# Hybrid layer: windowed attention with sinks, RWKV-style recurrence, and gated feed-forward

A Trainium2 kernel in Tile, and a series of changes to it. Each change is traced through the code, then its result is given.

The dense phases stream weights in chunks of `[P, D]`, split operands into high and low parts, and project blocks of 512 tokens into DRAM tiles such as `proj_d`. Between those matmuls, `tick` advances generators for attention tiles, low-rank gates and `rwkv` units, each unit but the meta one covering 256 tokens of one head pair in four chunks of 64. Attention steps on turn 0, the oldest of several `rwkv` units on turn 1, the rest on turn 2, and a new unit starts once the youngest has taken `LAG` = 14 steps. Each unit inverts small triangular blocks on GpSimd, passes them through `xt_d` into the shared tile `td`, and updates the state `sd` chunk by chunk. Matmuls are chained in emission order by `InOrder`, and the framework derives every semaphore from the order in which the code emits accesses to a tile.

## The inputs

The reference program's inputs, by name, type and shape:

~~~text
x: float32 [1, 2048, 1024]
meta_tokens: float32 [16, 1024]
norm_mix_g: float32 [1, 1024]
w_in: float32 [1, 1024, 4640]
b_in: float32 [1, 4640]
attn_sinks: float32 [1, 8]
rwkv_mix: float32 [1, 1824]
rwkv_w0: float32 [1, 512]
rwkv_w2: float32 [1, 64, 512]
rwkv_a0: float32 [1, 512]
rwkv_a2: float32 [1, 64, 512]
rwkv_g2: float32 [1, 160, 512]
rwkv_k_k: float32 [1, 512]
rwkv_k_a: float32 [1, 512]
rwkv_r_k: float32 [1, 8, 64]
rwkv_ln_w: float32 [1, 512]
rwkv_ln_b: float32 [1, 512]
w_br_attn: float32 [1, 512, 1024]
w_br_rwkv: float32 [1, 512, 1024]
w_o: float32 [1, 1024, 1024]
norm_ffn_g: float32 [1, 1024]
w_ffn_gate: float32 [1, 1024, 2816]
w_ffn_up: float32 [1, 1024, 2816]
w_ffn_down: float32 [1, 2816, 1024]
norm_final_g: float32 [1024]
~~~

## The kernel

This version passes the check below. Parts that the changes do not touch are left out, as marked.

~~~python
from contextlib import ExitStack
import numpy as np
import concourse.bass as bass
import concourse.tile as tile
from concourse import mybir
from concourse._compat import with_exitstack
F32 = mybir.dt.float32
F32R = mybir.dt.float32r
AF = mybir.ActivationFunctionType
ALU = mybir.AluOpType
AX = mybir.AxisListType
PSUM = bass.MemoryType.PSUM
DRAM = bass.MemoryType.DRAM
P = 128
D = 1024
SEQ = 2048
NM = 16
TB = 512
NB = SEQ // TB
TU = 256
NU = SEQ // TU
CH = 64
KT = D // P
DFF = 2816
NFF = DFF // P
NCH_IN = 37
LORA0 = 6
PAIR0 = 9
ORDER = [6, 7, 8, 9, 10, 11, 4, 5, 0, 1, 2, 3] + list(range(12, 37))
GATE0 = 21
NPROJ = 21
META_CH = range(4, 21)
LAG = 14
WAIT_INV = 9
WAIT_IN = 2
WAIT_NORM = 3
STEP = 4.0
TURNS = 3
NORM_US = 4.0
AHEAD = 4
PIN_AT = 3
C_DEC = float(np.exp(np.float64(-0.5)))
_CC = {}
# ... lines 44 to 48 left out
NCONST = _o
NKEPT = _CC["blk"][0]
_VC = {}
# ... lines 52 to 56 left out
NVEC = _o
@with_exitstack
def layer(ctx, tc, x, meta, w_in, w_br, w_o, w_gate, w_up, w_down, w2a, a2, g2, vecs, sinks, gfin,
          consts, rope, out):
    nc = tc.nc
    V, A, G, S = nc.vector, nc.scalar, nc.gpsimd, nc.sync
    class InOrder:
        last = None
        def __getattr__(self, n):
            f = getattr(nc.tensor, n)
            def g(*p, **k):
                r = f(*p, **k)
                if self.last is not None:
                    tc.add_manual_dep(r.ins, self.last, mybir.DependencyInfo(
                        mybir.DependencyClass.NoSync, mybir.DependencyReason.DATA), reason="order")
                self.last = r.ins.name
                return r
            return g
    T = InOrder()
    def late(r):
        tc.keep_in_program_order(r)
        return r
    pool = lambda name, bufs=1, **k: ctx.enter_context(tc.tile_pool(name=name, bufs=bufs, **k))
# ... lines 80 to 86 left out
    def f32(ap):
        return ap.bitcast(F32)
    proj_d = dp.tile([NPROJ, P, NM + SEQ], F32, name="proj_d")
    gate_d = dp.tile([16, P, SEQ], F32, name="gate_d")
    y_d = dp.tile([8, P, SEQ], F32, name="y_d")
    lt_d = dp.tile([4 * NU + 1, 16, 32, 32], F32, name="lt_d")
    xt_d = dp.tile([4 * NU + 1, 16, 32, 32], F32, name="xt_d")
    cst = cp.tile([P, NKEPT], F32, name="cst")
    A.dma_start(cst[:, 0:P], consts[:, 0:P])
    half = cp.tile([P, 1], F32, name="half")
    V.memset(half, 0.5)
    cc = lambda n: cst[:, _CC[n][0]:_CC[n][1]]
    vec = cp.tile([P, NVEC], F32, name="vec")
    A.dma_start(vec, vecs)
    def vc(n, j, rows=slice(None)):
        return vec[rows, _VC[n][0] + j:_VC[n][0] + j + 1]
    def vr(n):
        return vec[:, _VC[n][0]:_VC[n][1]]
    ident = cc("ident")
    w2t = cp.tile([65, 512], F32, name="w2t")
    a2s = cp.tile([P, 512], F32R, name="a2s")
    g2s = cp.tile([P, 2, 512], F32R, name="g2s")
    g2r = cp.tile([P, 512], F32R, name="g2r")
    blk = cp.tile([P, P], F32R, name="blk")
    snk = cp.tile([P, 8], F32, name="snk")
    def m1_tile(name):
        return dn.tile([P, P], F32, tag="m1", bufs=1, name=name)
    def load_rest():
        for o, i in ((cst[:, P:], consts[:, P:NKEPT]), (w2t, w2a), (snk, sinks.to_broadcast([P, 8]))):
            S.dma_start(o, i)
        def raw(name, *parts):
            t = dn.tile([P, 512], F32, tag="ld", bufs=4, name="raw_" + name)
            for o, i in parts:
                S.dma_start(t[o], i)
            return t
# ... lines 122 to 124 left out
        for w, rows, src in ((a2s, 64, a2), (g2r, 32, g2[128:160])):
            t = raw(w.name, *[(slice(r, r + rows), src) for r in range(0, P, rows)])
            hi = mx.tile([P, 512], F32R, tag="q0", bufs=1, name="hi_" + w.name)
# ... lines 128 to 133 left out
    mhalf = cp.tile([P, 8], F32, name="mhalf")
    V.memset(mhalf, -0.5)
    hb_in = cp.tile([P, 37], F32, name="hb_in")
    V.tensor_scalar(hb_in, vr("b_in"), 0.5, None, op0=ALU.mult)
    omix = cp.tile([P, 15], F32, name="omix")
    V.tensor_scalar(omix, vr("mix"), -1.0, 1.0, op0=ALU.mult, op1=ALU.add)
    nkk = cp.tile([P, 4], F32, name="nkk")
    V.tensor_scalar(nkk, vr("k_k"), -1.0, None, op0=ALU.mult)
    hka = cp.tile([P, 4], F32, name="hka")
    V.tensor_scalar(hka, vr("k_a"), 0.5, None, op0=ALU.mult)
    oka = cp.tile([P, 4], F32, name="oka")
    V.tensor_scalar(oka, vr("k_a"), -0.5, 1.0, op0=ALU.mult, op1=ALU.add)
    ha0 = cp.tile([P, 4], F32, name="ha0")
    V.tensor_scalar(ha0, vr("a0"), 0.5, None, op0=ALU.mult)
    class High:
        def __init__(self, e):
            self.e = e
        def __getattr__(self, n):
            f = getattr(self.e, n)
            def g(*p, **k):
                with tc.high_priority():
                    return f(*p, **k)
            return g
    HA, HV = High(A), High(V)
    def chunk(src, name, pin=False):
        with tc.high_priority():
            raw = dn.tile([P, D], F32, tag="wraw", bufs=2, name=f"wr_{name}")
            r = S.dma_start(raw, src)
            if name == "in_0_%d" % ORDER[0]:
                late(r)
        hi, lo = (dn.tile([P, D], F32R, tag="wsp", bufs=5, name=f"w{q}_{name}") for q in "hl")
        made = HA.activation(hi, raw, AF.Copy), HV.tensor_sub(lo, raw, f32(hi))
        if pin:
            late(made[0]), late(made[1])
        return hi, lo
    def mm3(ps, lh, ll, rh, rl, start, stop):
        T.matmul(ps, lh, rh, start=start, stop=False)
        T.matmul(ps, lh, rl, start=False, stop=False)
        T.matmul(ps, ll, rh, start=False, stop=stop)
    def rstd_half(ss, src, rows, hf, junk):
        HA.activation(junk[:rows, :512], src[:, hf * 512:(hf + 1) * 512], AF.Square, accum_out=ss[:rows, hf:hf + 1])
    def rstd_end(ss, rows):
        HV.tensor_add(ss[:rows, 2:3], ss[:rows, 0:1], ss[:rows, 1:2])
        HV.tensor_scalar(ss[:rows, 2:3], ss[:rows, 2:3], 1.0 / D, 1e-6, op0=ALU.mult, op1=ALU.add)
        G.tensor_tensor(ss[:rows, 3:4], ss[:rows, 2:3], mhalf[:rows, 0:1], op=ALU.pow)
        return ss[:rows, 3:4]
    def junk(name):
        return dn.tile([P, 512], F32, tag="tmp", bufs=2, name=f"jk_{name}")
    def stat(name):
        return dn.tile([P, 4], F32, tag="stat", bufs=8, name=f"ss_{name}")
    def rstd_of(src, rows, name, junk):
        ss = stat(name)
        for hf in range(2):
            rstd_half(ss, src, rows, hf, junk)
        return rstd_end(ss, rows)
    class Acts:
        def __init__(self, rows, gname, name):
            self.rows, self.gname, self.name = rows, gname, name
            self.acts, self.made = [None] * KT, 0
        def make(self, n=1):
            ks = range(self.made, min(self.made + n, KT))
            pts = [psd.tile([P, 512], F32, tag="pd", name=f"pt_{self.name}_{k}") for k in ks]
# ... lines 196 to 200 left out
            for k, pt in zip(ks, pts):
                a = dn.tile([P, 2, 512], F32R, tag="act", bufs=8, name=f"act_{self.name}_{k}")
# ... lines 203 to 206 left out
        def __getitem__(self, k):
            n = min(k + 3, KT) - self.made
            if n > 0:
                self.make(n)
            return self.acts[k]
    um = dn.tile([P, KT, 2, NM], F32R, tag="k4", bufs=4, name="um")
    def meta_norm():
        xm = dn.tile([P, D], F32, tag="k4", bufs=4, name="xm")
        S.dma_start(xm[:NM], meta)
        jk = dn.tile([P, 512], F32, tag="tmp", bufs=2, name="jk_m")
        r = rstd_of(xm[:NM], NM, "m", jk)
        HV.tensor_scalar(xm[:NM], xm[:NM], r, None, op0=ALU.mult)
        pt = psd.tile([P, 512], F32, tag="pd", name="pt_m")
        for k in range(KT):
            T.transpose(pt[:, k * NM:(k + 1) * NM], xm[:NM, k * P:(k + 1) * P], ident[:NM, :NM])
        uf = dn.tile([P, KT, NM], F32, tag="m1", bufs=1, name="uf_m")
# ... lines 223 to 226 left out
    def meta_chunk(ci, w):
        pm = psd.tile([P, 512], F32, tag="pd", name=f"pm_{ci}")
        for k in range(KT):
            c = slice(k * P, (k + 1) * P)
            T.matmul(pm[:2 * NM, :P], um[:, k].rearrange("p q t -> p (q t)"), w[0][:, c], start=k == 0, stop=k == KT - 1)
            T.matmul(pm[:NM, :P], um[:, k, 0], w[1][:, c], start=False, stop=k == KT - 1, skip_group_check=True)
        m1 = m1_tile(f"m1_{ci}")
        HV.tensor_copy(m1[:2 * NM], pm[:2 * NM, :P])
        def rest():
            pq = psd.tile([P, 512], F32, tag="pd", name=f"pq_{ci}")
            T.matmul(pq[:, :NM], m1[:2 * NM], cc("sum16")[:2 * NM], start=True, stop=True)
            m2 = dn.tile([P, NM], F32, tag="m2", bufs=2, name=f"m2_{ci}")
            HV.tensor_scalar(m2, pq[:, :NM], vc("b_in", ci), None, op0=ALU.add)
            S.dma_start(proj_d[ci][:, 0:NM], m2)
            emitted[0].add(ci)
        return rest
    def product(ps, w, acts, after=None, mid=None):
        for k in range(KT):
            c = slice(k * P, (k + 1) * P)
            a = acts[k]
            mm3(ps, w[0][:, c], w[1][:, c], a[:, 0], a[:, 1], k == 0, k == KT - 1)
            if after and k >= AHEAD:
                after.make()
            if mid and k == PIN_AT:
                mid()
            yield 0.65
    def in_chunk(b, ci, u, w, after=None, mid=None):
        ps = psd.tile([P, 512], F32, tag="pd", name=f"pi_{b}_{ci}")
        yield from product(ps, w, u, after, mid)
        o = dn.tile([P, 512], F32, tag="ld", bufs=4, name=f"po_{b}_{ci}")
        if ci < GATE0:
            HA.activation(o, ps, AF.Identity, bias=vc("b_in", ci))
            HA.dma_start(proj_d[ci][:, NM + b * TB:NM + (b + 1) * TB], o)
        else:
            HA.activation(o, ps, AF.Tanh, bias=hb_in[:, ci:ci + 1], scale=0.5)
            HA.dma_start(gate_d[ci - GATE0][:, b * TB:(b + 1) * TB], o)
    nxt = [None]
    emitted = [set() for _ in range(NB)]
    def rows_of(b):
        rows = []
        xa = dn.tile([P, 4, D], F32, tag="h", name=f"x_{b}")
# ... lines 268 to 270 left out
        for t in range(4):
            xt = xa[:, t]
            jk = dn.tile([P, 512], F32, tag="tmp", bufs=2, name=f"jk_{b}_{t}")
# ... lines 274 to 278 left out
    def phase_a(b):
# ... lines 280 to 282 left out
        ws = []
        mid = lambda ci: lambda: ws.append(chunk(w_in[ci], f"in_{b}_{ci}", True))
        for n_, ci in enumerate(ORDER):
            w = ws.pop(0) if ws else chunk(w_in[ci], f"in_{b}_{ci}")
# ... lines 287 to 301 left out
    def add_to_h(h, ms, src, name, last=None):
        ws = {}
        def part(t, hf):
            if hf not in ws:
                ws[hf] = chunk(src[hf], f"{name}_{hf}")
            w = ws[hf]
            c = slice(hf * 512, (hf + 1) * 512)
            ps = psd.tile([P, 512], F32, tag="pd", name=f"ph_{name}_{t}_{hf}")
            q = slice(t * P, (t + 1) * P)
            for k in range(2):
                v = slice(k * 512, (k + 1) * 512)
                mm3(ps, ms[k][:, 0, q], ms[k][:, 1, q], w[0][:, v], w[1][:, v], k == 0, k == 1)
                yield 0.65
            HV.scalar_tensor_tensor(h[:, t, c], ps, 0.5, h[:, t, c], op0=ALU.mult, op1=ALU.add)
# ... lines 316 to 324 left out
    class Ys:
        def __init__(self, b):
            self.b, self.made = b, []
            self.early = [self.load(dn.tile([P, 2, 512], F32, tag="k4", bufs=4, name=f"ye_{k}"), 2 * k, 2)
                          for k in range(4)] if b == 0 else None
        def load(self, t, k, n):
            S.dma_start(t, y_d[k:k + n, :, self.b * TB:(self.b + 1) * TB].rearrange("n p t -> p n t"))
            return t
        def __getitem__(self, k):
            while len(self.made) < KT:
                self.make()
            return self.made[k]
        def make(self):
            k = len(self.made)
            if self.early:
                yl = self.early[k // 2][:, k % 2]
            else:
                yl = self.load(dn.tile([P, 1, 512], F32, tag="ld", bufs=4, name=f"yl_{self.b}_{k}"), k, 1)[:, 0]
            a = dn.tile([P, 2, 512], F32R, tag="act", bufs=8, name=f"ya_{self.b}_{k}")
            HA.activation(a[:, 0], yl, AF.Copy)
            HV.tensor_sub(a[:, 1], yl, f32(a[:, 0]))
            self.made.append(a)
    def split_of(src, name):
        m = dn.tile([P, 2, 512], F32R, tag="k4", bufs=4, name=f"mg_{name}")
        HA.activation(m[:, 0], src, AF.Copy)
        HV.tensor_sub(m[:, 1], src, f32(m[:, 0]))
        return m
    def phase_c(b):
        tk = slice(b * TB, (b + 1) * TB)
        h = dn.tile([P, 4, D], F32, tag="h", name=f"h_{b}")
# ... lines 355 to 358 left out
        for f in range(KT):
            tg = []
            for q in range(2):
                g_ = dn.tile([P, 512], F32, tag="ld", bufs=4, name=f"tg_{b}_{f}_{q}")
# ... lines 363 to 367 left out
            for q in range(2):
                ps = psd.tile([P, 512], F32, tag="pd", name=f"pb_{b}_{f}_{q}")
# ... lines 370 to 375 left out
                mt = dn.tile([P, 512], F32, tag="tmp", bufs=2, name=f"mt_{b}_{f}_{q}")
# ... lines 377 to 384 left out
        def normed(t, hf):
# ... lines 386 to 388 left out
            if hf:
                r = rstd_end(st[t], P)
                if t < 2:
                    xt = dn.tile([P, D], F32, tag="k4", bufs=4, name=f"f_{b}_{t}")
                    rows.append((xt[:, :512], xt[:, 512:]))
                else:
                    rows.append([dn.tile([P, 512], F32, tag="ld", bufs=4, name=f"f_{b}_{t}_{q}") for q in range(2)])
# ... lines 396 to 401 left out
        ws = [chunk(w_gate[0], f"g_{b}_0")]
        mids = [lambda: ws.append(chunk(w_up[0], f"u_{b}_0", True)),
                lambda: ws.append(chunk(w_gate[1], f"g_{b}_1", True))]
        for n in range(NFF):
            pss = []
            for nm, src in (("g", w_gate), ("u", w_up)):
                w = ws.pop(0) if ws else chunk(src[n], f"{nm}_{b}_{n}")
                ps = psd.tile([P, 512], F32, tag="pd", name=f"p{nm}_{b}_{n}")
                yield from product(ps, w, fz, mid=mids.pop(0) if mids else None)
                pss.append(ps)
            th = dn.tile([P, 512], F32, tag="tmp", bufs=2, name=f"th_{b}_{n}")
# ... lines 413 to 419 left out
        gft = dn.tile([P, D], F32, tag="k4", bufs=4, name=f"gft_{b}")
# ... lines 421 to 437 left out
    sd = [cp.tile([P, P], F32, name=f"sd{j}") for j in range(4)]
    for j in range(4):
        G.memset(sd[j], 0.0)
    bkd = cp.tile([P, 2, 4, P], F32, name="bkd")
    vds = [cp.tile([P, 4, P], F32, name=f"vd{q}") for q in range(2)]
    td = cp.tile([P, 4, P], F32, name="td")
    rd = cp.tile([P, P], F32, name="rd")
    ud = cp.tile([P, P], F32, name="ud")
    for t in (bkd, *vds, td, rd):
        G.memset(t, 0.0)
    gmask = cst[:, _CC["gstrict"][0]:_CC["gincl"][1]]
    def shift(o, src, w, mi):
        late(A.activation(o, src[:, 1:w + 1], AF.Copy, scale=omix[:, mi:mi + 1]))
        V.scalar_tensor_tensor(o, src[:, 0:w], vc("mix", mi), o, op0=ALU.mult, op1=ALU.add)
    def load_proj(ci, n, w, c0, name, tag, bufs):
        t = mx.tile([P, n, w + 1], F32, tag=tag, bufs=bufs, name=name)
        if c0 is None:
            G.memset(t, 0.0)
            S.dma_start(t[:, :, w + 1 - NM:w + 1], proj_d[ci:ci + n, :, 0:NM].rearrange("f p t -> p f t"))
        else:
            S.dma_start(t, proj_d[ci:ci + n, :, c0 - 1:c0 + w].rearrange("f p t -> p f t"))
        return t
    loras = {}
    def lora(i):
# ... lines 462 to 465 left out
        lm = mx.tile([P, nf, w], F32R, tag="lm", bufs=1, name=f"lm_{i}")
        dl = mx.tile([P, TU], F32R, tag="dl", bufs=1, name=f"dl_{i}")[:, :w]
        th = mx.tile([65, TU], F32, tag="th", bufs=1, name=f"thl_{i}")
        gh = None if m else mx.tile([P, TU], F32R, tag="gh", bufs=1, name=f"gh_{i}")
        V.memset(th[64:65, :w], 1.0)
        for f in range(nf):
            o = mx.tile([P, TU], F32, tag="tw", bufs=2, name=f"lr_{i}_{f}")[:, :w]
# ... lines 473 to 482 left out
            hi = mx.tile([P, TU], F32R, tag="tl", bufs=2, name=f"hi_{i}_{f}")[:, :w]
# ... lines 484 to 489 left out
            else:
                for q in range(4):
                    r32 = slice(32 * q, 32 * q + 32)
                    if q % 2:
                        V.tensor_sub(lm[r32, 2], o[r32], f32(hi[r32]))
                    else:
                        A.activation(lm[r32, 2], f32(hi[r32]), AF.Copy)
        loras[i] = lm, dl, gh, th
    n = TU // CH
    def rwkv(i, j):
        lm, dl, gh, th = loras[i]
        m = i is None
        uid = 4 * NU if m else 4 * i + j
        nm = f"{i}_{j}"
        t1 = lambda s, b=1: mx.tile([P, TU], F32, tag=s, bufs=b, name=f"{s}_{nm}")
        cv = lambda ap: ap.rearrange("p (c t) -> p c t", t=CH)
        rkv = mx.tile([P, 3, TU], F32, tag="rkv", bufs=1, name=f"rkv_{nm}")
        if m:
            rp = mx.tile([P, 2, 4, CH + 1], F32, tag="ldp", bufs=1, name=f"rp_{nm}")
# ... lines 509 to 531 left out
        pa = psg.tile([P, 512], F32, tag="pg", name=f"pa_{nm}")
        ta, kp = t1("ta"), t1("kp")
        for t in range(2):
            T.matmul(pa[:, 508 + 2 * t:510 + 2 * t], sq[:, t * P:(t + 1) * P], cc("sel2"), start=True, stop=True)
        if m:
            sg = mx.tile([P, 4, P], F32, tag="qr", bufs=1, name=f"sig_{nm}")[:CH]
            for f in range(4):
                T.matmul(pa[:, f * CH:(f + 1) * CH], a2s[:, f * P:(f + 1) * P], lm[:, 0], start=True, stop=False)
                T.matmul(pa[:, f * CH:(f + 1) * CH], a2s[:, f * P:(f + 1) * P], dl, start=False, stop=True)
        else:
            T.matmul(pa[:, :TU], a2s[:, j * P:(j + 1) * P], lm[:, 0], start=True, stop=False)
            T.matmul(pa[:, :TU], a2s[:, j * P:(j + 1) * P], dl, start=False, stop=True)
        pz = psg.tile([P, 512], F32, tag="pg", name=f"pz_{nm}")
        if m:
            for f in range(4):
                T.matmul(pz[:CH, f * P:(f + 1) * P], th[:, :CH], w2t[:, f * P:(f + 1) * P], start=True, stop=True)
        else:
            sg = mx.tile([P, 2, P], F32, tag="pe", bufs=1, name=f"sig_{nm}")
            for t in range(2):
                T.matmul(pz[:, t * P:(t + 1) * P], th[:, t * P:(t + 1) * P], w2t[:, j * P:(j + 1) * P], start=True, stop=True)
        sgf = sg.rearrange("p t f -> p (t f)")
        A.activation(sgf, pz[:sgf.shape[0], :sgf.shape[1]], AF.Tanh, scale=0.5)
        A.activation(sgf, sgf, AF.Identity, scale=0.5, bias=half[:sgf.shape[0]])
        rnb = mx.tile([P, n], F32, tag="rnb", bufs=4, name=f"rnb_{nm}")
# ... lines 556 to 569 left out
        if not m:
            rk = t1("tw", 2)
            V.scalar_tensor_tensor(rk, rm, vc("r_k", j), kp, op0=ALU.mult, op1=ALU.mult)
            rkh = mx.tile([P, TU], F32R, tag="tl", bufs=2, name=f"rkh_{nm}")
            rkl = mx.tile([P, TU], F32R, tag="tw", bufs=2, name=f"rkl_{nm}")
            A.activation(rkh, rk, AF.Copy)
            V.tensor_sub(rkl, rk, f32(rkh))
            pgt = psg.tile([P, 512], F32, tag="pg", name=f"pgt_{nm}")
            jc = slice(j * P, (j + 1) * P)
            mm3(pgt[:, :TU], g2s[:, 0, jc], g2s[:, 1, jc], gh, lm[:, 1], True, False)
            T.matmul(pgt[:, :TU], g2r[:, jc], lm[:, 2], start=False, stop=True)
            gs = t1("gs", 3)
            A.activation(gs, pgt[:, :TU], AF.Copy)
        yield
        yield
        pc = psg.tile([P, 512], F32, tag="pg", name=f"pc_{nm}")
        if m:
            for f in range(4):
                T.matmul(pc[:, 65 * f:65 * f + 65], sg[:, f], cc("tri")[:CH, :65], start=True, stop=True)
        else:
            for t in range(2):
                T.matmul(pc[:, t * 130:(t + 1) * 130], sg[:, t], cc("tri"), start=True, stop=True)
        pcv = pc[:, :65 * n].rearrange("p (c t) -> p c t", t=65)
        pe = mx.tile([P, n, 65], F32, tag="pe", bufs=1, name=f"pe_{nm}")
        A.activation(pe, pcv, AF.Exp)
        pi = mx.tile([P, n, CH], F32, tag="pi", bufs=1, name=f"pi_{nm}")
        A.activation(pi, pcv[:, :, 1:65], AF.Exp, scale=-1.0)
        if not m:
            pbo = psg.tile([P, 512], F32, tag="pg", name=f"pbo_{nm}")
            T.matmul(pbo[:, :TU], blk, rkh, start=True, stop=False)
            T.matmul(pbo[:, :TU], blk, rkl, start=False, stop=True)
            bv = t1("bv", 3)
            V.tensor_mul(bv, vm, pbo[:, :TU])
        tb = t1("tw", 2)
        V.scalar_tensor_tensor(tb, ta, 1.0, kn, op0=ALU.add, op1=ALU.mult)
        ar = mx.tile([P, n, 2, CH], F32, tag="ar", bufs=2, name=f"ar_{nm}")
        V.tensor_mul(ar[:, :, 0], cv(kn), pe[:, :, 0:64])
        for h in range(2):
            hb = slice(64 * h, 64 * h + 64)
            V.tensor_mul(bkd[hb, 0, :, hb], cv(tb)[hb], pi[hb])
            V.tensor_mul(bkd[hb, 1, :, hb], cv(kp)[hb], pi[hb])
        V.tensor_mul(ar[:, :, 1], cv(rm), pe[:, :, 1:65])
        fc = mx.tile([P, n], F32, tag="fc", bufs=4, name=f"fc_{nm}")
        V.tensor_copy(fc, pe[:, :, 64])
        if not m:
            V.tensor_mul(fc[:, 0:n - 1], pe[:, 0:n - 1, 64], pe[:, 1:n, 64])
            pe0 = mx.tile([P, 1], F32, tag="pe0", bufs=4, name=f"pe0_{nm}")
            V.tensor_copy(pe0, pe[:, 0, 64:65])
        yield
        yield
        gt = []
        for x in range(2):
            pg = psg.tile([P, 512], F32, tag="pg", name=f"pg_{nm}_{x}")
            for c in range(n):
                T.matmul(pg[:, c * P:(c + 1) * P], bkd[:, x, c], ar[:, c], start=True, stop=True)
            g = mx.tile([P, n, 2, CH], F32, tag="g", bufs=4, name=f"g_{nm}_{x}")
            pv = pg.rearrange("p (c q t) -> p c q t", q=2, t=CH)
            if x == 0:
                V.tensor_mul(g[:, :, 0], pv[:, :, 0], rnb.unsqueeze(2).to_broadcast([P, n, CH]))
                for h in range(2):
                    for q in range(2):
                        r32, o = slice(64 * h + 32 * q, 64 * h + 32 * q + 32), slice(32 * q, 32 * q + 32)
                        m0 = (2 * q + h) * 4
                        S.dma_start(lt_d[uid, m0:m0 + n].rearrange("c j i -> j c i"), g[r32, :, 0, o])
                V.tensor_mul(g[:, :, 1], pv[:, :, 1], cc("gincl").unsqueeze(1).to_broadcast([P, n, CH]))
            else:
                V.tensor_mul(g.rearrange("p c q t -> p c (q t)"), pg.rearrange("p (c f) -> p c f", f=P),
                             gmask.unsqueeze(1).to_broadcast([P, n, P]))
            gt.append(g)
        gb, gk = gt
        lt = mx.tile([P, 32, 32], F32, tag="lt", bufs=1, name=f"lt_{nm}")
        S.dma_start(lt.rearrange("p j i -> p (j i)"),
                    lt_d[uid].rearrange("m j i -> m (j i)").unsqueeze(0).to_broadcast([8, 16, 1024]))
        xv = mx.tile([P, 4, 32], F32, tag="xv", bufs=1, name=f"xv_{nm}")
        S.dma_start(xv.rearrange("p c i -> p (c i)"), consts[:, slice(*_CC["x0"])])
        for r in range(31):
            n_ = 31 - r
            pr = mx.tile([P, 4, 32], F32, tag="pr", bufs=1, name=f"pr_{nm}_{r}")
            G.tensor_mul(pr[:, :, :n_], xv[:, :, r:r + 1].to_broadcast([P, 4, n_]),
                         lt[:, r, r + 1:].unsqueeze(1).to_broadcast([P, 4, n_]))
            G.tensor_add(xv[:, :, r + 1:], xv[:, :, r + 1:], pr[:, :, :n_])
        yield
        bt = mx.tile([P, 2, n, P], F32, tag="bt", bufs=2, name=f"bt_{nm}")
        vd = vds[(uid + m) % 2]
        for x in range(2):
            pb = psg.tile([P, 512], F32, tag="pg", name=f"pb_{nm}_{x}")
            for c in range(n):
                T.transpose(pb[:, c * P:(c + 1) * P], bkd[:, x, c], ident)
            A.activation(bt[:, x], pb.rearrange("p (c f) -> p c f", f=P), AF.Copy)
            if x == 0:
                yield
        pvv = psg.tile([P, 512], F32, tag="pg", name=f"pvv_{nm}")
        for t in range(2):
            T.transpose(pvv[:, t * P:(t + 1) * P], vm[:, t * P:(t + 1) * P], ident)
        pvt = pvv[:, :2 * P].rearrange("p (t f) -> p t f", f=P)
        for q in range(2):
            for h in range(2):
                hb, qb = slice(64 * h, 64 * h + 64), slice(64 * q, 64 * q + 64)
                if q == h:
                    V.tensor_copy(vd[hb, q::2, hb], pvt[qb, :, hb])
                else:
                    A.activation(vd[hb, q::2, hb], pvt[qb, :, hb], AF.Copy)
        for _ in range(WAIT_INV):
            yield
        S.dma_start(xt_d[uid].rearrange("m (b c) i -> b m (c i)", c=4), xv.rearrange("p c i -> p (c i)"))
        lo, hi = [slice(64 * h, 64 * h + 32) for h in range(2)], [slice(64 * h + 32, 64 * h + 64) for h in range(2)]
        for h in range(2):
            for q, r32 in ((0, lo[h]), (1, hi[h])):
                m0 = (2 * q + h) * 4
                S.dma_start(td[r32, :, r32], xt_d[uid, m0:m0 + 4].rearrange("m j i -> j m i"))
        yield
        tq = mx.tile([P, n, 32], F32, tag="tl", bufs=2, name=f"tq_{nm}")
        for h in range(2):
            late(V.transpose(tq[lo[h]], td[lo[h], :, lo[h]]))
        yield
        pqs = [psg.tile([P, 512], F32, tag="pg", name=f"pq_{nm}_{h}") for h in range(2)]
        for h in range(2):
            for c in range(n):
                T.matmul(pqs[h][hi[h], c * 32:(c + 1) * 32], gb[lo[h], c, 0, 32:64], tq[lo[h], c], start=True, stop=True)
            A.activation(tq[hi[h]], pqs[h][hi[h], :P].rearrange("p (c i) -> p c i", i=32), AF.Copy)
        yield
        pqs = [psg.tile([P, 512], F32, tag="pg", name=f"pq2_{nm}_{h}") for h in range(2)]
        for h in range(2):
            for c in range(n):
                T.matmul(pqs[h][lo[h], c * 32:(c + 1) * 32], tq[hi[h], c], td[hi[h], c, hi[h]], start=True, stop=True)
            A.activation(td[lo[h], :, hi[h]], pqs[h][lo[h], :P].rearrange("p (c i) -> p c i", i=32), AF.Copy)
        if not m:
            V.tensor_scalar(sd[j], sd[j], pe0, None, op0=ALU.mult)
            yt = mx.tile([P, 2, P], F32, tag="yt", bufs=1, name=f"yt_{nm}")
        for c in range(n):
            s = sd[c if m else j]
            ch = psc.tile([P, 512], F32, tag="ch", name=f"ch_{nm}_{c}")
            see, un, new = (ch[:, k * P:(k + 1) * P] for k in range(3))
            more = dict(start=False, stop=True, skip_group_check=True)
            T.matmul(see, gk[:, c].rearrange("p q t -> p (q t)"), vd[:, c], start=True, stop=True)
            T.matmul(see, ar[:, c].rearrange("p q t -> p (q t)"), s, **more)
            for h in range(2):
                hb = slice(64 * h, 64 * h + 64)
                A.activation(rd[hb, hb], see[0:64, hb], AF.Copy)
            sf = mx.tile([P, P], F32, tag="sf", bufs=1, name=f"sf_{nm}_{c}")
            A.activation(sf, s, AF.Copy, scale=fc[:, c:c + 1])
            yield
            T.matmul(un, td[:, c], rd, **more)
            V.tensor_scalar(ud, un, rnb[:, c:c + 1], None, op0=ALU.mult)
            T.matmul(new, bt[:, 1, c], vd[:, c], **more)
            yield
            T.matmul(new, bt[:, 0, c], ud, **more)
            V.scalar_tensor_tensor(s, new, fc[:, c:c + 1], sf, op0=ALU.mult, op1=ALU.add)
            if not m:
                T.matmul(see, gb[:, c].rearrange("p q t -> p (q t)"), ud, **more)
                A.activation(yt[64 * (c % 2):64 * (c % 2) + 64, c // 2], see[64:128], AF.Copy)
            yield
        if m:
            return
        y4 = yt.rearrange("p t (h v) -> p (t h) v", v=64)
        st = mx.tile([P, 4, 4], F32, tag="gst", bufs=2, name=f"gst_{nm}")
        V.tensor_reduce(st[:, 0], y4, axis=AX.X, op=ALU.add)
        V.tensor_scalar(st[:, 0], st[:, 0], -1.0 / 64, None, op0=ALU.mult)
        V.tensor_add(y4, y4, st[:, 0].unsqueeze(2).to_broadcast([P, 4, 64]))
        ysq = mx.tile([P, 4, 64], F32, tag="tl", bufs=2, name=f"ysq_{nm}")
        A.activation(ysq, y4, AF.Square)
        V.tensor_reduce(st[:, 1], ysq, axis=AX.X, op=ALU.add)
        V.tensor_scalar(st[:, 2], st[:, 1], 1.0 / 64, 64e-5, op0=ALU.mult, op1=ALU.add)
        G.tensor_tensor(st[:, 3], st[:, 2], mhalf[:, 0:4], op=ALU.pow)
        V.tensor_mul(y4, y4, st[:, 3].unsqueeze(2).to_broadcast([P, 4, 64]))
        for _ in range(WAIT_NORM):
            yield
        pyt = psg.tile([P, 512], F32, tag="pg", name=f"pyt_{nm}")
        for t in range(2):
            T.transpose(pyt[:, t * P:(t + 1) * P], yt[:, t], ident)
        yf = t1("tl", 2)
        A.activation(yf, pyt[:, :TU], AF.Identity, bias=vc("ln_b", j), scale=vc("ln_w", j))
        G.tensor_add(yf, yf, bv)
        G.tensor_mul(yf, yf, gs)
        S.dma_start(y_d[4 + j][:, i * TU:(i + 1) * TU], yf)
    kw = cp.tile([P, 2, 2, 272], F32R, name="kw")
    MC = slice(P, P + NM)
    def set_keys(k, cols):
        for g in range(2):
            gb = slice(64 * g, 64 * g + 64)
            for d in (gb, slice(64 - 64 * g, 128 - 64 * g)):
                A.activation(kw[d, g, 0, cols], k[gb], AF.Copy)
                V.tensor_sub(kw[d, g, 1, cols], k[gb], f32(kw[gb, g, 0, cols]))
    vzs = [cp.tile([P, 3, 64], F32, name=f"vz{q}") for q in range(2)]
    vm_t = cp.tile([P, P], F32, name="vm_t")
    for t in (*vzs, vm_t):
        G.memset(t, 0.0)
    def roped(o, src, rot, cs, w, name):
        G.tensor_mul(src, src, cs[:, 0])
        G.tensor_mul(rot, rot, cs[:, 1])
        G.tensor_add(o, src, rot)
    def load_rot(t, ci, n, c0, w):
        for q in range(4):
            s = q ^ 1
            S.dma_start(t[32 * q:32 * q + 32], proj_d[ci:ci + n, 32 * s:32 * s + 32, c0:c0 + w].rearrange("f p t -> p f t"))
    def attn_meta():
        cs = mx.tile([P, 2, P], F32, tag="cs", bufs=1, name="csm")[:, :, :NM]
        S.dma_start(cs, rope[:, :, 0:NM])
        k0 = mx.tile([P, 1, P], F32, tag="kl", bufs=1, name="km0")[:, :, :NM]
        k1 = mx.tile([P, 1, P], F32, tag="kr", bufs=1, name="km1")[:, :, :NM]
# ... lines 770 to 773 left out
        vt = mx.tile([P, P], F32, tag="vl", bufs=1, name="vl_m")
# ... lines 775 to 777 left out
        pv = psg.tile([P, 512], F32, tag="pg", name="pv_m")
        T.transpose(pv[:NM, :P], vt[:, :NM], ident)
        v0 = mx.tile([P, P], F32, tag="kr", bufs=1, name="v0_m")[:NM]
# ... lines 781 to 785 left out
    def attn(ti):
# ... lines 787 to 791 left out
        cs = mx.tile([P, 2, P], F32, tag="cs", bufs=1, name=f"cs_{ti}")
        S.dma_start(cs, rope[:, :, c0:c0 + P])
        q = mx.tile([P, 4, P], F32, tag="q", bufs=1, name=f"q_{ti}")
        qr = mx.tile([P, 4, P], F32, tag="qr", bufs=1, name=f"qr_{ti}")
        S.dma_start(q, proj_d[0:4, :, c0:c0 + P].rearrange("f p t -> p f t"))
        load_rot(qr, 0, 4, c0, P)
        kl = mx.tile([P, 1, P], F32, tag="kl", bufs=1, name=f"kl_{ti}")
        kr = mx.tile([P, 1, P], F32, tag="kr", bufs=1, name=f"kr_{ti}")
        S.dma_start(kl, proj_d[4:5, :, c0:c0 + P].rearrange("f p t -> p f t"))
        load_rot(kr, 4, 1, c0, P)
        vt = mx.tile([P, P], F32, tag="vl", bufs=1, name=f"vl_{ti}")
# ... lines 803 to 805 left out
        G.tensor_mul(q, q, b4(0))
        G.tensor_mul(qr, qr, b4(1))
        G.tensor_add(q, q, qr)
        roped(kl[:, 0], kl[:, 0], kr[:, 0], cs, P, ti)
        set_keys(kl[:, 0], own)
        def parts(g):
            gb, ob = slice(64 * g, 64 * g + 64), slice(64 - 64 * g, 128 - 64 * g)
            qs = mx.tile([P, 4, P], F32R, tag="q0", bufs=1, name=f"qs_{ti}_{g}")
            A.activation(qs[gb], q[gb], AF.Copy)
            V.tensor_sub(qs[ob], q[gb], f32(qs[gb]))
            return qs
        qs = parts(0)
        for _ in range(2):
            yield
        pv = psg.tile([P, 512], F32, tag="pg", name=f"pv_{ti}")
        T.transpose(pv[:, :P], vt, ident)
        A.activation(vzs[odd][:, 0::2], pv[:, :P].rearrange("p (g d) -> p g d", g=2), AF.Copy)
        smm = mx.tile([P, 4, 2, NM], F32, tag="kr", bufs=1, name=f"smm_{ti}")
        for g in range(2):
            gb = slice(64 * g, 64 * g + 64)
            nm = f"{ti}_{g}"
            sm = mx.tile([P, 4, 272], F32, tag="sm", bufs=1, name=f"sm_{nm}")
            ms = mx.tile([P, 4, 4], F32, tag="ms", bufs=2, name=f"ms_{nm}")
            for j in range(4):
                ps = psg.tile([P, 512], F32, tag="pg", name=f"psS_{nm}_{j}")
                for part in range(2):
                    T.matmul(ps[:, :f1], qs[:, j], kw[:, g, part, :f1], start=part == 0, stop=part == 1)
                V.tensor_tensor_reduce(sm[:, j, :f1], ps[:, :f1], mask[:, :f1], 0.125, snk[:, 4 * g + j:4 * g + j + 1],
                                       ALU.add, ALU.max, ms[:, 0, j:j + 1])
                if j % 2:
                    yield
            if g == 0:
                qs = parts(1)
            V.tensor_scalar(ms[:, 1], ms[:, 0], -1.0, None, op0=ALU.mult)
            for j in range(4):
                A.activation(sm[:, j, :f1], sm[:, j, :f1], AF.Exp, bias=ms[:, 1, j:j + 1], accum_out=ms[:, 2, j:j + 1])
            V.tensor_add(ms[:, 3], snk[:, 4 * g:4 * g + 4], ms[:, 1])
            A.activation(ms[:, 3], ms[:, 3], AF.Exp)
            V.tensor_add(ms[:, 2], ms[:, 2], ms[:, 3])
            V.reciprocal(ms[:, 2], ms[:, 2])
            for j in range(4):
                if j % 2:
                    A.activation(sm[:, j, :f1], sm[:, j, :f1], AF.Copy, scale=ms[:, 2, j:j + 1])
                else:
                    V.tensor_scalar(sm[:, j, :f1], sm[:, j, :f1], ms[:, 2, j:j + 1], None, op0=ALU.mult)
            V.tensor_copy(smm[:, :, g], sm[:, :, MC])
            yield
            yield
            yield
            for n_, (o, vv) in enumerate([(own.start, vzs[odd]), (other.start, vzs[1 - odd])][:2 if ti else 1]):
                pp = psg.tile([P, 512], F32, tag="pg", name=f"pp_{nm}_{o}")
                for j in range(4):
                    T.transpose(pp[:, j * P:(j + 1) * P], sm[:, j, o:o + P], ident)
                pt = mx.tile([P, 512], F32, tag="pt", bufs=1, name=f"ptt_{nm}_{o}")
                A.activation(pt, pp, AF.Copy)
                if g and not n_:
                    pm = psg.tile([P, 512], F32, tag="pg", name=f"ppm_{nm}")
                    T.transpose(pm[:, :P], smm.rearrange("p j g t -> p (j g t)"), ident)
                    ptm = mx.tile([P, 4, P], F32, tag="q0", bufs=1, name=f"ptm_{nm}")
                    V.tensor_mul(ptm, pm[:, :P].unsqueeze(1).to_broadcast([P, 4, P]),
                                 cc("mj").unsqueeze(2).to_broadcast([P, 4, P]))
                yield
                if g == n_ == 0:
                    py = psg.tile([P, 512], F32, tag="pg", name=f"py_{ti}")
                T.matmul(py, vv[:, g:g + 2].rearrange("p g d -> p (g d)"), pt, start=g == n_ == 0, stop=False)
        T.matmul(py, vm_t, ptm.rearrange("p j t -> p (j t)"), start=False, stop=True)
        A.activation(q, py.rearrange("p (j t) -> p j t", t=P), AF.Copy)
        A.dma_start(y_d[0:4, :, ti * P:(ti + 1) * P].rearrange("f p t -> p f t"), q)
    units = []
    todo_r = [(None, 0)] + [(i, j) for i in range(NU) for j in range(4)]
    asked = set()
    todo_a = [None] + list(range(2 * NU))
    def start(kind, gen, block):
        units.append([gen, 0, kind, block])
        next(gen)
    def tick():
        turn[0] = (turn[0] + 1) % TURNS
        rs = [u for u in units if u[2] == "r"]
        for u in list(units):
            if turn[0] != (0 if u[2] == "a" else 1 if len(rs) > 1 and u is rs[0] else 2):
                continue
            u[1] += 1
            if next(u[0], 0) == 0:
                units.remove(u)
        if todo_r and turn[0] == 2:
            i, j = todo_r[0]
            b = (i or 0) // 2
            young = min((u[1] for u in units if u[2] == "r"), default=LAG)
            if young >= LAG - 3 and i not in asked and set(range(6, 9)) <= emitted[b]:
                asked.add(i)
                start("l", lora(i), b)
            if young >= LAG and i in loras and set(
                    range(9, 21) if i is None else range(PAIR0 + 3 * j, PAIR0 + 3 * j + 3)) <= emitted[b]:
                todo_r.pop(0)
                start("r", rwkv(i, j), b)
        if todo_a and turn[0] == 0 and not any(u[2] == "a" for u in units):
            ti = todo_a[0]
            b = (ti or 0) // 4
            if set(range(6)) <= emitted[b]:
                todo_a.pop(0)
                start("a", attn_meta() if ti is None else attn(ti), b)
    turn = [0]
    def open_(b):
        return (any(u[3] <= b for u in units) or any((i or 0) // 2 <= b for i, _ in todo_r)
                or any((t or 0) // 4 <= b for t in todo_a))
# ... lines 911 to 919 left out
def _perm_head():
    return list(range(0, 8)) + list(range(16, 40)) + list(range(8, 16)) + list(range(40, 64))
# ... lines 922 to 938 left out
def _k_major(w, n):
    return np.ascontiguousarray(w.reshape(KT, P, n, P).transpose(2, 1, 0, 3)).reshape(n, P, KT * P)
def _row_pairs(w):
    n = w.shape[0] // (2 * P)
    return np.ascontiguousarray(w.reshape(n, 2, P, 2, 512).transpose(0, 3, 2, 1, 4)).reshape(n, 2, P, D)
# ... lines 944 to 1004 left out
def kernel(**inputs):
    import concourse.bacc as _bacc
    from concourse.bass_utils import run_bass_kernel_spmd as _run
    nc = _bacc.Bacc("TRN2", target_bir_lowering=False, num_devices=1)
    arrays, args = {}, []
    for name, a in _arrays(inputs).items():
        a = np.ascontiguousarray(a)
        arrays[f"in_{name}"] = a
        args.append(nc.dram_tensor(f"in_{name}", a.shape, mybir.dt.from_np(a.dtype), kind="ExternalInput").ap())
    args.append(nc.dram_tensor("out_0", (SEQ, D), F32, kind="ExternalOutput").ap())
    with tile.TileContext(nc, schedule_with_timeline_sim=True) as tc:
        layer(tc, *args)
    r = _run(nc, [arrays], core_ids=[0])
    return r.results[0]["out_0"].reshape(1, SEQ, D)
~~~

## The check

Each version is built for the chip and then run in the instruction-level simulator with its race detector on. The run must end, and the outputs must be finite and agree with the reference within bounds. A version can fail by a data race (a PSUM bank conflict among them), a semaphore race, a deadlock, NaN or inf, wrong values, a read of memory that it has not written, or a refusal by the build. The simulator fills memory that was never written with NaN and refuses most reads of bytes that still belong to an earlier tile. Tile gives a tile its slot at its first write; tiles of one tag take their slots in the order in which the code first writes them, while other ready work may be reordered; a deadlock over slots is found when the kernel is built.

## Change 1, to the kernel above

~~~diff
--- before.py
+++ after.py
@@ -671,12 +671,13 @@
                     A.activation(vd[hb, q::2, hb], pvt[qb, :, hb], AF.Copy)
         for _ in range(WAIT_INV):
             yield
-        S.dma_start(xt_d[uid].rearrange("m (b c) i -> b m (c i)", c=4), xv.rearrange("p c i -> p (c i)"))
+        G.dma_start(xt_d[uid].rearrange("m (b c) i -> b m (c i)", c=4), xv.rearrange("p c i -> p (c i)"))
+        yield
         lo, hi = [slice(64 * h, 64 * h + 32) for h in range(2)], [slice(64 * h + 32, 64 * h + 64) for h in range(2)]
         for h in range(2):
             for q, r32 in ((0, lo[h]), (1, hi[h])):
                 m0 = (2 * q + h) * 4
-                S.dma_start(td[r32, :, r32], xt_d[uid, m0:m0 + 4].rearrange("m j i -> j m i"))
+                G.dma_start(td[r32, :, r32], xt_d[uid, m0:m0 + 4].rearrange("m j i -> j m i"))
         yield
         tq = mx.tile([P, n, 32], F32, tag="tl", bufs=2, name=f"tq_{nm}")
         for h in range(2):
~~~

The change issues the `xt_d` store and the four `td` loads from the GpSimd queue instead of SP, with a new `yield` between them. Two things are to be checked: whether the loads of `td` wait until the store to `xt_d` has landed, and whether a unit's last read of `td` is emitted before the next unit's loads.

`xt_d` is a tile like any other. The store writes all of `xt_d[uid]`, and the four loads read `xt_d[uid, m0:m0 + 4]` with `m0` of 0, 8, 4 and 12, inside what was stored. The Trainium skill's DMA page says that sharing a queue does not order two DMAs and that a completion semaphore does. The framework sees the read after the write on `xt_d` and puts that wait before the loads, so they fetch landed data. Neither transfer transposes, so the GpSimd queue can carry both.

Counting printed yields from 0, the store stays in segment 15, the loads move to 16, and `T.matmul(un, td[:, c], rd, **more)` for chunk 3 moves from 28 to 29. Neighbouring units are 14 segments apart, and 13 after the oldest ends on turn 1 and the middle one misses a turn 2. When a unit emits 16, the older one has emitted 29, its last read of `td`.

The longer unit also fits its slots: `ar`, with `bufs=2`, is last read in 28, and the second unit after writes its own in segment 2, with the oldest at 29. `g` and `bt` are last read in 30, and that unit writes its own in 4 and 5, with the oldest at 31 and 32. `yt`, with `bufs=1`, is last read in 34, and the next unit first writes its own in 21, when the older one has emitted 34.

Verdict: it passes the check.

Result: the version passed the check.

## Change 2, to the kernel above

~~~diff
--- before.py
+++ after.py
@@ -650,7 +650,7 @@
             G.tensor_add(xv[:, :, r + 1:], xv[:, :, r + 1:], pr[:, :, :n_])
         yield
         bt = mx.tile([P, 2, n, P], F32, tag="bt", bufs=2, name=f"bt_{nm}")
-        vd = vds[(uid + m) % 2]
+        vd = vds[uid % 2]
         for x in range(2):
             pb = psg.tile([P, 512], F32, tag="pg", name=f"pb_{nm}_{x}")
             for c in range(n):
~~~

The change picks the `vds` buffer by `uid % 2` instead of `(uid + m) % 2`, which alters the choice for the meta unit alone. Two things are to be checked: whether successive units after the meta unit still alternate between the buffers, and whether the meta unit's last read of its `vd` is emitted before the first ordinary unit writes its own.

An ordinary unit has `uid = 4 * i + j`, so successive units have 0, 1, 2 and so on. For them `m` is false and `uid % 2` alternates between `vds[0]` and `vds[1]`. The meta unit has `uid = 4 * NU` = 32. It formerly took 33 % 2 = 1; now it takes 0, the same buffer as unit (0, 0), which follows it.

Count printed yields from 0. A unit fills its `vd` in segment 6, through `vd[hb, q::2, hb]` for q of 0 and 1, which covers all four chunk indices. It reads chunk c in segment 18 + 3c for `see` and 19 + 3c for `new`, so the last read is in 28. Unit (0, 0) starts when the meta unit has done `LAG` = 14 steps, and a distance of 22 would be needed to clear segment 28.

When unit (0, 0) emits segment 6, the meta unit has emitted 20, which covers only chunk 0. Its chunks 1 to 3, from segment 21 on, read the values of the first tokens. In the meta unit `s = sd[c if m else j]`, so `sd[1]` to `sd[3]` begin with a wrong state, and the output is wrong from the first row.

Verdict: it gives wrong values.

Result: the version gave wrong values.

~~~text
output 0 (1, 2048, 1024): relative error 1.539e-01 (under 2e-2 is asked for); farthest at (0, 0, 153): -128.18507385253906 for 205.9424285888672
~~~

## Change 3, to the kernel above

~~~diff
--- before.py
+++ after.py
@@ -671,7 +671,7 @@
                     A.activation(vd[hb, q::2, hb], pvt[qb, :, hb], AF.Copy)
         for _ in range(WAIT_INV):
             yield
-        S.dma_start(xt_d[uid].rearrange("m (b c) i -> b m (c i)", c=4), xv.rearrange("p c i -> p (c i)"))
+        G.dma_start(xt_d[uid].rearrange("m (b c) i -> b m (c i)", c=4), xv.rearrange("p c i -> p (c i)"))
         lo, hi = [slice(64 * h, 64 * h + 32) for h in range(2)], [slice(64 * h + 32, 64 * h + 64) for h in range(2)]
         for h in range(2):
             for q, r32 in ((0, lo[h]), (1, hi[h])):
@@ -703,6 +703,7 @@
             more = dict(start=False, stop=True, skip_group_check=True)
             T.matmul(see, gk[:, c].rearrange("p q t -> p (q t)"), vd[:, c], start=True, stop=True)
             T.matmul(see, ar[:, c].rearrange("p q t -> p (q t)"), s, **more)
+            T.matmul(new, bt[:, 1, c], vd[:, c], **more)
             for h in range(2):
                 hb = slice(64 * h, 64 * h + 64)
                 A.activation(rd[hb, hb], see[0:64, hb], AF.Copy)
~~~

The change issues the `xt_d` store from the GpSimd queue and inserts a matmul of `bt[:, 1, c]` and `vd[:, c]` into `new` after the `see` matmuls. Two things are to be checked: whether the `td` loads on SP wait for the `xt_d` store to land, and whether `new` holds each of its products exactly once when `s` is updated.

The store to `xt_d[uid]` now leaves on the GpSimd queue while the loads into `td` stay on SP. Both name the same tile `xt_d`, so the framework makes SP wait on the store's completion semaphore before it issues the loads. No yield is added, so the distance between units is unchanged. The first place holds.

`ch` is `[P, 512]` F32, 2 KiB per partition, which is one PSUM bank; `see`, `un` and `new` are its columns 0 to 127, 128 to 255 and 256 to 383. The first `see` matmul has `start=True`. The Trainium skill's PSUM page states that this clears the written-bits of the whole bank, and that a later matmul without the flag overwrites where the bit is clear and adds where it is set.

The inserted matmul meets clear bits in `new`, overwrites and sets them. After the yield, the original `T.matmul(new, bt[:, 1, c], vd[:, c], **more)` meets set bits and adds the same product again. Then `bt[:, 0, c]` times `ud` is added once. `new` holds its key-value product twice when `V.scalar_tensor_tensor(s, new, ...)` folds it into `s`, in every chunk of every unit, the meta unit included. The states and all that reads them are wrong.

Verdict: it gives wrong values.

Result: the version gave wrong values.

~~~text
output 0 (1, 2048, 1024): relative error 4.195e-01 (under 2e-2 is asked for); farthest at (0, 879, 483): -44.3362922668457 for 137.56871032714844
~~~
